# Two-layer transformer trunk with attention, state-scan, MLA mixers and FFN

A Trainium2 kernel in Tile, and a series of changes to it. Each change is traced through the code, then its result is given.

The kernel keeps 1024 features of 768 tokens (512 latent, 256 context) as eight `x` tiles and runs two layers, each with four mixers (`gqa` plain, `gqa` banded with a sink, `scan`, and MLA through `mla_prologue` and `attention`), an output projection and a gated FFN. Most operands are split into a high and a low F32R part, and the matmuls sum the products of those parts in PSUM. `run` interleaves Python generators by weight, so the step counts of the streams fix the order in which the code writes tiles. Most SBUF tiles share the tag `s3` with 41 slots, weights use `w4` with 16, and PSUM has `b2` with 2 buffers of two banks and `b1` with 4 of one bank. The framework derives the semaphores from the tile accesses and gives each tile its slot at its first write.

## The inputs

The reference program's inputs, by name, type and shape:

~~~text
x: float32 [1, 512, 1024]
c: float32 [1, 1024]
ctx: float32 [1, 256, 1024]
c_ctx: float32 [1024]
norm1_w: float32 [2, 1024]
w_mod: float32 [2, 1024, 6144]
b_mod: float32 [2, 6144]
w_in: float32 [2, 1024, 2408]
attn_q_norm: float32 [2, 64]
attn_k_norm: float32 [2, 64]
ssm_conv_w: float32 [2, 768, 3]
ssm_conv_b: float32 [2, 768]
ssm_dt_bias: float32 [2, 2, 4]
ssm_a_log: float32 [2, 2, 4]
ssm_d: float32 [2, 4]
ssm_norm_w: float32 [2, 256]
win_sink: float32 [2, 4]
mla_q_norm: float32 [2, 192]
mla_w_uq: float32 [2, 192, 384]
mla_kv_norm: float32 [2, 128]
mla_w_ukv: float32 [2, 128, 512]
w_out: float32 [2, 1024, 1024]
norm2_w: float32 [2, 1024]
ffn_w_up: float32 [2, 1024, 5632]
ffn_conv_w: float32 [2, 2816, 3]
ffn_conv_b: float32 [2, 2816]
ffn_w_down: float32 [2, 2816, 1024]
final_norm_w: float32 [1024]
~~~

## The kernel

This version passes the check below. Parts that the changes do not touch are left out, as marked.

~~~python
from contextlib import ExitStack
import numpy as np
import concourse.bass as bass
import concourse.tile as tile
from concourse import mybir
from concourse._compat import with_exitstack
F32 = mybir.dt.float32
F32R = mybir.dt.float32r
BF16 = mybir.dt.bfloat16
I32 = mybir.dt.int32
AF = mybir.ActivationFunctionType
ALU = mybir.AluOpType
AX = mybir.AxisListType
D = 1024
SEQ = 512
CTX = 256
TOK = SEQ + CTX
DEPTH = 2
KD = D // 128
D_FF = 2816
NJ = D_FF // 128
HD = 64
GRID_W = 64
THETA = 10000.0
EPS = 1e-6
NEG = -1e30
QS = HD ** -0.5
DS = 96 ** -0.5
GROUPS = (2, 4, 6, 8, 10, 12, 14, 16, 19)
LOOK = 3
AHEAD = 10
NA, NC, NS = 0, 0, 12
WY = 4
WA, WC, WM, WD = 0.3, 0.3, 1.0, 1.0
N_S3 = 41
N_W4 = 16
N_TINY = 27
SD = (1, 3)
STEP = 256
NP1 = 8
WP = 0.3
WQ, DQ = 0, 0
V0, V1, HC = 3, 0, 12
TK = 2
POOLK = (1, 3, 5, 7)
UPS = [(j, i) for j in range(NJ) for i in (1, 0)]
LASTM = 4
HA, HB = 0, 2
H2 = [(slice(0, 256), 0), (slice(256, SEQ), 0)]
LAT = slice(0, SEQ)
CT = slice(SEQ, TOK)
SEG = [LAT, CT]
SEGW = [SEQ, CTX]
LC = [(LAT, 0), (CT, 1)]
PARTS = [
    ("n1", 8), ("n2", 8), ("bmod", 48), ("qn", 1), ("kn", 1), ("scw", 18), ("scb", 6), ("snw", 2),
    ("sd", 2), ("mqn", 2), ("mkn", 1), ("fcw", 66), ("fcb", 22), ("sink", 4), ("dtb", 8), ("alog", 8),
]
POFF = {}
# ... lines 60 to 63 left out
NPAR = _o
CONSTS = [("ident", 128), ("ones", 128), ("sel", 2), ("fnw", 8), ("cosA", 512), ("sinA", 512), ("cosM", 512),
          ("sinM", 512), ("uf", 128), ("ub", 128), ("bones", 128)]
N_CON0 = 266
COFF = {}
# ... lines 69 to 72 left out
NCON = _o
SWAP16 = [(i + 16) % 32 for i in range(32)]
SWAP8 = [(i // 16) * 16 + (i + 8) % 16 for i in range(32)]
T_AQ, T_AK, T_CQ, T_CK, T_Z, T_X, T_B, T_C, T_DQ, T_DX, T_DKV = 0, 2, 3, 5, 6, 8, 10, 12, 14, 15, 16
NT_IN = 17
@with_exitstack
def trunk(ctx: ExitStack, tc: tile.TileContext, a, out):
    nc = tc.nc
    pe, act, dve, pool = nc.tensor, nc.scalar, nc.vector, nc.gpsimd
    P1 = ctx.enter_context(tc.tile_pool(name="keep", bufs=1))
    PW = ctx.enter_context(tc.tile_pool(name="work", bufs=2))
    PX = ctx.enter_context(tc.tile_pool(name="spill", bufs=1, space=bass.MemoryType.DRAM))
    xd = PX.tile([128, KD, TOK], F32, name="xd")
    PS = ctx.enter_context(tc.tile_pool(name="ps", bufs=2, space=bass.MemoryType.PSUM))
    def b2(name):
        return PS.tile([128, 1024], F32, tag="b2", name=name, bufs=2)
    def b1(name):
        return PS.tile([128, 512], F32, tag="b1", name=name, bufs=4)
    def acc(name, segs):
        return [b1(name)[:, 0:SEGW[s]] for s in segs]
    def acc2(name, segs):
        t = b2(name)
        return [t[:, SEG[s]] for s in segs]
    def s3(name, dt=F32, shape=(TOK,)):
        n = int(np.prod(shape))
        t = PW.tile([128, TOK], dt, tag="s3", name=name, bufs=N_S3)[:, :n]
        if len(shape) == 2:
            t = t.rearrange("p (a b) -> p a b", b=shape[1])
        elif len(shape) == 3:
            t = t.rearrange("p (a b c) -> p a b c", b=shape[1], c=shape[2])
        return t
    def w4(name, shape=(1024,), dt=F32R):
        n = int(np.prod(shape))
        t = PW.tile([128, 1024], dt, tag="w4", name=name, bufs=N_W4)[:, :n]
        if len(shape) == 2:
            t = t.rearrange("p (a b) -> p a b", b=shape[1])
        elif len(shape) == 3:
            t = t.rearrange("p (a b c) -> p a b c", b=shape[1], c=shape[2])
        return t
    def tiny(name, w=48):
        return PW.tile([128, 48], F32, tag="tiny", name=name, bufs=N_TINY)[:, :w]
    def mm(out, lhsT, rhs, start, stop, **kw):
        pe.matmul(out, lhsT, rhs, start=start, stop=stop, **kw)
    def split(hi, lo, src):
        act.copy(hi, src)
        dve.tensor_tensor(lo, src, hi.bitcast(F32), op=ALU.subtract)
    def psplit(hi, lo, src):
        act.copy(hi, src)
        pool.tensor_tensor(lo, src, hi.bitcast(F32), op=ALU.subtract)
    def run(*streams):
        live = [[g, w, 0.0] for g, w in streams]
        while live:
            s = min(live, key=lambda e: e[2])
            try:
                next(s[0])
                s[2] += 1.0 / s[1]
            except StopIteration:
                live.remove(s)
    def waits(n):
        for _ in range(n):
            yield
    def chain(*gens):
        for g in gens:
            yield from g
    x = []
    def get_x(src, sl=slice(0, TOK), new=True):
        if new:
            x[:] = [s3(f"x{m}") for m in range(KD)]
        for m in range(KD):
            nc.sync.dma_start(x[m][:, sl], src[:, m, sl])
    cT = P1.tile([128, KD, 2], F32, tag="cT", name="cT")
    con = P1.tile([128, NCON], F32, tag="con", name="con")
    par = [P1.tile([128, NPAR], F32, tag=f"par{l}", name=f"par{l}") for l in range(DEPTH)]
    cb = P1.tile([128, 3, 128], BF16, tag="cb", name="cb")
    nc.sync.dma_start(cT, a["cT"])
    nc.sync.dma_start(par[0], a["par"][0])
    nc.sync.dma_start(con[:, :N_CON0], a["con"][:, :N_CON0])
    def C(n):
        o, w = COFF[n]
        return con[:, o:o + w]
    def par_at(l, n, i=0, w=1):
        o, _ = POFF[n]
        return par[l][:, o + i:o + i + w]
    ident, ones, bones = C("ident"), C("ones"), C("bones")
    cact = P1.tile([128, KD, 32], F32, tag="cact", name="cact")
    dve.memset(cact, 0.0)
    act.activation(cact[:, :, 0:2], cT, AF.Silu)
    mod = [P1.tile([128, 2, 48], F32, tag=f"mod{l}", name=f"mod{l}") for l in range(DEPTH)]
    def mod_chunks(l, chs):
        for ch in chs:
            ps = b1("psm")
            for c in range(2):
                for q in range(2):
                    wm = w4("wm", (4, 256), F32)
                    nc.sync.dma_start(wm, a["wmod"][l, 2 * ch + c, q])
                    for g in range(4):
                        mm(ps[32 * g:32 * g + 32, 256 * c:256 * c + 256], cact[:, 4 * q + g, :], wm[:, g, :], q == 0, q == 1,
                           tile_position=(0, 32 * g))
                yield
            row = s3("mrow", F32, (512,))
            act.copy(row, ps)
            for i in range(4):
                mm(ps[:, 2 * i:2 * i + 2], row[:, 128 * i:128 * i + 128], C("sel"), True, True)
            dve.tensor_tensor(
                mod[l][:, :, 4 * ch:4 * ch + 4], ps[:, 0:8].rearrange("p (i t) -> p t i", t=2),
                par_at(l, "bmod", 4 * ch, 4).unsqueeze(1).to_broadcast([128, 2, 4]), op=ALU.add)
            yield
    def mod_pool(l, chs):
        for hc in [2 * ch + c for ch in chs for c in range(2)]:
            accs = s3("macc", F32, (2, 256))
            for q in range(2):
                wm = w4("wm", (4, 256), F32)
                nc.sync.dma_start(wm, a["wmod"][l, hc, q])
                for g in range(4):
                    first = q == 0 and g == 0
                    tmp = accs if first else s3("mtmp", F32, (2, 256))
                    for t in range(2):
                        pool.tensor_scalar(tmp[:, t], wm[:, g], cact[:, 4 * q + g, t:t + 1], 1.0, op0=ALU.mult, op1=ALU.mult)
                    if not first:
                        pool.tensor_tensor(accs, accs, tmp, op=ALU.add)
                    yield
            ps = b1("psm")
            for t in range(2):
                for i in range(2):
                    mm(ps[:, 2 * t + i:2 * t + i + 1], accs[:, t, 128 * i:128 * i + 128], ones[:, 0:1], True, True)
            dve.tensor_tensor(
                mod[l][:, :, 2 * hc:2 * hc + 2], ps[:, 0:4].rearrange("p (t i) -> p t i", i=2),
                par_at(l, "bmod", 2 * hc, 2).unsqueeze(1).to_broadcast([128, 2, 2]), op=ALU.add)
            yield
    def load_w(src, n=KD * 128):
        raw = w4("raw", (1024,), F32)[:, :n]
        nc.sync.dma_start(raw, src)
        hl = (w4("whi")[:, :n], w4("wlo")[:, :n])
        split(*hl, raw)
        return hl
# ... lines 208 to 222 left out
    def rstd_cols(ps, n, w):
        y = tiny("ny", w)
        for _ in rstd_steps(ps, n, w, y):
            pass
        return y
# ... lines 228 to 239 left out
    def tok_sums(ps, sqs, segs, rhs, w=1):
        for s in segs:
            for j in range(SEG[s].start // 128, SEG[s].stop // 128):
                for i, (sq, r) in enumerate(sqs):
                    mm(ps[:, w * j:w * j + w], sq[:r, 128 * j:128 * j + 128], rhs[:r, :], i == 0, i == len(sqs) - 1)
    class Norm:
        def __init__(self, parts, mods=None, srcs=()):
            self.parts, self.mods, self.srcs, self.ps, self.hls = parts, mods, srcs, None, None
            self.sq, self.hi, self.lo, self.t, self.gens = {}, [], [], {}, []
        def prefetch(self):
            self.hls = [load_w(src) for src in self.srcs]
        def start(self, i, wait=0):
            self.gens.append(self.stats(i, wait))
        def tick(self, n=1):
            for _ in range(n):
                if self.gens and next(self.gens[0], self) is self:
                    self.gens.pop(0)
        def drain(self):
            while self.gens:
                self.tick()
# ... lines 260 to 295 left out
        def first(self, i, k):
            sl, s = self.parts[i]
            if i == 0 and k % 4 == 0:
                self.scales(k // 4)
            t = s3("ht")[:, :sl.stop - sl.start]
            dve.scalar_tensor_tensor(t, x[k][:, sl], self.sct[:, s, k:k + 1], self.ps[:, sl], op0=ALU.mult, op1=ALU.mult)
            self.t[i, k] = t
# ... lines 303 to 323 left out
        def load():
            if norm.hls is None:
                norm.prefetch()
            return norm.hls
# ... lines 328 to 373 left out
    def gemm(items):
        posts = []
        def step():
            for g in list(posts):
                if next(g, posts) is posts:
                    posts.remove(g)
        w = items[0][0]()
        for i, (_, begin, *late) in enumerate(items):
            late = late[0] if late else 0
            quanta, post = begin(w)
            for q, _ in enumerate(quanta):
                if q == late and i + 1 < len(items):
                    w = items[i + 1][0]()
                step()
                yield
            if next(post, posts) is not posts:
                posts.append(post)
        while posts:
            step()
            yield
# ... lines 394 to 407 left out
    def mixers(l, norm, halfway, mods):
# ... lines 409 to 412 left out
        QW = TOK if wc else SEQ
        def in_tile(t, segs, post, mw=128):
            def begin(hl):
                take, rest = post()
                return dense(take, hl, h, segs, mw, STEP), rest
            return (lambda: load_w(a["win"][l, t]), begin)
        def rope(dst, src, cos, sin, mask, rows=slice(0, 128)):
            sh = s3("rsh")
            dve.stream_shuffle(sh[rows, LAT], src[rows, LAT], mask)
            dve.tensor_tensor(dst[rows, LAT], src[rows, LAT], cos[rows], op=ALU.mult)
            pool.tensor_tensor(sh[rows, LAT], sh[rows, LAT], sin[rows], op=ALU.mult)
            dve.tensor_tensor(dst[rows, LAT], dst[rows, LAT], sh[rows, LAT], op=ALU.add)
        class Half:
            def __init__(self, prep, score, todo, vhl, yf, hh, tok0, sink, ctxq):
                self.__dict__.update(locals())
        def scores(hf, qi):
# ... lines 429 to 456 left out
            return p, n, t0
        def turn(hf, qi, got):
            p, n, t0 = got
            if qi == 0 and not hf.ctxq:
# ... lines 461 to 480 left out
        def values(hf):
            yp = b1("psy")
            vhl = hf.vhl()
            def pr(i, kt, c0, c1):
                if hf.ctxq:
                    return hf.pb[:, i, kt, c0:c1]
                return hf.pa[i][:, kt, c0:c1] if kt < 4 else hf.pb[:, i, kt - 4, c0:c1]
# ... lines 488 to 494 left out
            t = PW.tile([64, 256], F32, tag="yt", name="yt", bufs=1)
            act.copy(t, yp[64:128, 0:256])
            dve.tensor_tensor(hf.yf()[64 * hf.hh:64 * hf.hh + 64, hf.tok0:hf.tok0 + 256], yp[0:64, 0:256], t, op=ALU.add)
        def attention(halves):
            units = []
            for hf in halves:
                units += [(hf, 0)] if hf.ctxq else [(hf, 0), (hf, 1)]
            got = {}
            n = len(units)
            for i in range(n + LOOK + 1):
                for j in range(i, min(n, i + AHEAD + 1)):
                    units[j][0].prep()
                if i < n:
                    got[i] = scores(*units[i])
                j = i - LOOK - 1
                if j >= 0 and (j + 1 == n or units[j + 1][1] == 0):
                    values(units[j][0])
                j = i - LOOK
                if 0 <= j < n:
                    turn(*units[j], got.pop(j))
                yield
        ALL6 = [(j, j, 0, 256) for j in range(6)]
        CTX2 = [(0, 4, 0, 256), (1, 5, 0, 256)]
        def once(f):
            box = []
            def g():
                if not box:
                    box.append(f())
                return box[0]
            return g
        def gqa(q, k, vt, sinkp, banded, ys):
            kmap = [(0, 256, 0), (512, 256, 256), (256, 256, 512)] if banded else [(0, TOK, 0)]
            cpos = 256 if banded else 512
            pos = (0, 1, 4, 5)
            halves = []
            for kv in range(2):
                r0 = slice(64 * kv, 64 * kv + 64)
                def get_kv(r0=r0, kv=kv):
                    kh, kl = s3("kh", F32R), s3("kl", F32R)
                    for s0, n, d0 in kmap:
                        for r in (slice(0, 64), slice(64, 128)):
                            act.copy(kh[r, d0:d0 + n], k[r0, s0:s0 + n])
                        for r in (slice(0, 64), slice(64, 128)):
                            pool.tensor_tensor(kl[r, d0:d0 + n], k[r0, s0:s0 + n], kh[r0, d0:d0 + n].bitcast(F32),
                                              op=ALU.subtract)
                    vhl = s3("vhl", F32R, (6, 128))
                    psplit(vhl[:, :, 0:64], vhl[:, :, 64:128], vt[:, :, 64 * kv:64 * kv + 64])
                    ys.append(s3("yf"))
                    return kh, kl, vhl, ys[-1]
                get_kv = once(get_kv)
                for hh in range(2):
                    hd = 2 * kv + hh
                    rh = slice(64 * hh, 64 * hh + 64)
                    rl = slice(64 - 64 * hh, 128 - 64 * hh)
                    def get_q(kv=kv, rh=rh, rl=rl):
                        qh = s3("qh", F32R)
                        act.copy(qh[rh, :QW], q[kv][rh, :QW])
                        pool.tensor_tensor(qh[rl, :QW], q[kv][rh, :QW], qh[rh, :QW].bitcast(F32), op=ALU.subtract)
                        return qh
                    get_q = once(get_q)
                    def prep(get_kv=get_kv, get_q=get_q):
                        get_kv()
                        get_q()
                    def sink(hd=hd):
                        return None if sinkp is None else (sinkp[0][:, hd:hd + 1], sinkp[1][:, hd:hd + 1])
                    def sc_mm(ps, q0, c0, w, masks=(), get_kv=get_kv, get_q=get_q, rh=rh):
                        kh, kl = get_kv()[:2]
                        qh = get_q()
                        qs = slice(q0, q0 + 128)
                        for o in range(0, w, 512):
                            n = min(512, w - o)
                            mm(ps[:, o:o + n], qh[:, qs], kh[:, c0 + o:c0 + o + n], True, False)
                            ms = [m for m in masks if o <= m[1] < o + n]
                            mm(ps[:, o:o + n], qh[rh, qs], kl[rh, c0 + o:c0 + o + n], False, not ms)
                            for i, (mi, mo) in enumerate(ms):
                                mm(ps[:, mo:mo + 128], cb[:, 0, :], cb[:, mi, :], False, i == len(ms) - 1)
                    def vhl(get_kv=get_kv):
                        return get_kv()[2]
                    def yf(get_kv=get_kv):
                        return get_kv()[3]
                    for hb in range(2):
                        def score(ps, qi, hb=hb, sc_mm=sc_mm):
                            i = 2 * hb + qi
                            if not banded:
                                sc_mm(ps, 128 * i, 0, TOK)
                                return TOK, 0
                            t0, t1 = ((0, 4), (0, 5), (1, 6), (2, 6))[i]
                            masks = []
                            if i > 0:
                                masks.append((1, (pos[i - 1] - t0) * 128))
                            if i < 3:
                                masks.append((2, (pos[i + 1] - t0) * 128))
                            sc_mm(ps, 128 * i, 128 * t0, 128 * (t1 - t0), masks)
                            return 128 * (t1 - t0), t0
                        if banded:
# ... lines 590 to 595 left out
                        else:
                            todo = ALL6
                        halves.append(Half(prep, score, todo, vhl, yf, hh, 256 * hb, sink, False))
                    if wc:
                        def score(ps, qi, sc_mm=sc_mm):
                            sc_mm(ps, 512 + 128 * qi, cpos, CTX)
                        halves.append(Half(prep, score, CTX2, vhl, yf, hh, SEQ, sink, True))
            return attention(halves)
        qn = tiny("qn", 1)
        dve.tensor_scalar(qn, par_at(l, "qn"), QS, None, op0=ALU.mult)
        def a_post(dst, w, segs):
            def post():
                sq, qw = s3("sq"), s3("qw")
                def take(s, p):
                    act.activation(sq[:, SEG[s]], p, AF.Square)
                    act.activation(qw[:, SEG[s]], p, AF.Copy, scale=w)
                return take, rest(sq, qw)
            def rest(sq, qw):
                pn = b1("psn")
                tok_sums(pn, [(sq, 128)], segs, bones[:, 0:128:64], 2)
                y = rstd_cols(pn, HD, 12 if len(segs) > 1 else 8)
                rope(dst, qw, C("cosA"), C("sinA"), SWAP16)
                yield
                yield
# ... lines 620 to 633 left out
            def load():
                if j == 0:
                    vta.append(s3("vta", F32, (6, 128)))
                    vtc.append(s3("vtc", F32, (6, 128)))
                    box[:] = [(k0, k1, load_w(a["wv"][l][:, 264 * k0:264 * k1], (k1 - k0) * 264))
                              for k0, k1 in ((0, 3), (3, 6), (6, 8))]
# ... lines 640 to 650 left out
                def post():
                    act.copy(vta[0][:, j, :], pv[:, 0:128])
                    act.copy(vtc[0][:, j, :], pv[:, 128:256])
                    dve.tensor_copy(dtr[:, j, :], pv[:, 256:264])
                    yield
# ... lines 656 to 658 left out
        def c_post(sc, segs, box):
            def post():
                dst = s3("cqk")
                box.append(dst)
                qw = s3("qw", F32, (SEQ,))
                def take(s, p):
                    act.activation(dst[:, CT] if s else qw, p, AF.Copy, scale=sc)
                return take, rest(dst, qw)
            def rest(dst, qw):
                rope(dst, qw, C("cosA"), C("sinA"), SWAP16)
                yield
            return post
# ... lines 671 to 673 left out
        def d_post(box, segs, r, then=None):
            def post():
                box.append(s3("dlow"))
                t = box[-1]
                def take(s, p):
                    act.copy(t[0:r, SEG[s]], p[0:r])
                return take, then() if then else iter(())
            return post
        def norm_split(srcs, n, segs, res):
            W = TOK if len(segs) > 1 else SEQ
# ... lines 684 to 712 left out
        def kv_then():
            yield from norm_split([(dkv[0], 128, par_at(l, "mkn"))], 128, both, ckv)
# ... lines 715 to 719 left out
        def x_post(i, segs):
            W = TOK if len(segs) > 1 else SEQ
            def post():
                c = s3("cv")
                def take(s, p):
                    b, e, w = SEG[s].start, SEG[s].stop, SEGW[s]
                    act.activation(c[:, b:e], p, AF.Identity, bias=hw[:, 18 + i:19 + i], scale=hw[:, 3 * i + 1:3 * i + 2])
                    dve.scalar_tensor_tensor(c[:, b + 1:e], p[:, 0:w - 1], hw[:, 3 * i:3 * i + 1], c[:, b + 1:e],
                                             op0=ALU.mult, op1=ALU.add)
                    dve.scalar_tensor_tensor(c[:, b:e - 1], p[:, 1:w], hw[:, 3 * i + 2:3 * i + 3], c[:, b:e - 1],
                                             op0=ALU.mult, op1=ALU.add)
                return take, rest(c)
            def rest(c):
                dst, th = s3(f"xbc{i}"), s3("th")
                xbc.append(dst)
                act.activation(th[:, :W], c[:, :W], AF.Tanh)
                dve.scalar_tensor_tensor(dst[:, :W], th[:, :W], 1.0, c[:, :W], op0=ALU.add, op1=ALU.mult)
                yield
            return post
        def z_post():
            zs.append(s3("zs"))
            zh, th = s3("zh"), s3("th")
            def take(s, p):
                act.activation(th[:, SEG[s]], p, AF.Tanh, scale=0.5)
                act.activation(zh[:, SEG[s]], p, AF.Copy, scale=0.5)
            return take, z_rest(zh, th)
        def z_rest(zh, th):
            dve.scalar_tensor_tensor(zs[-1][:, :QW], th[:, :QW], 1.0, zh[:, :QW], op0=ALU.add, op1=ALU.mult)
            yield
# ... lines 749 to 754 left out
        def c8(t):
            return t.rearrange("p (c e) -> p c e", e=8)
        def dch(t):
            return t.rearrange("p (d c h) -> p d c h", d=2, c=6)
        def cdh(t):
            return t.rearrange("p (c d h) -> p d c h", c=6, d=2)
        def col(t, d, c):
            return t[:, 24 * d + 4 * c:24 * d + 4 * c + 4]
        def scan():
            xs, bm, cm = xbc[0:2], xbc[2:4], xbc[4:6]
            v, e_, s_, r_, s2 = (tiny(n) for n in ("dtv", "dte", "dts", "dtp", "dt2"))
# ... lines 766 to 800 left out
            def xt(c):
                return xtk[c // 3][:, c % 3, :]
            def bt(c):
                return btk[c // 3][:, c % 3, :]
            def hs(c, d):
                return hin[2 * d + c // 3][:, c % 3, :]
# ... lines 807 to 915 left out
            yield
            y = tiny("ny", QW // 128)
            for i, _ in enumerate(rstd_steps(pn, 256, QW // 128, y)):
                if i % 4 == 3:
                    yield
# ... lines 921 to 923 left out
            for t in range(2):
                for s, r in zip(qsegs, rs):
                    dve.scalar_tensor_tensor(y_b[t][:, SEG[s]], y_b[t][:, SEG[s]], par_at(l, "snw", t), r, op0=ALU.mult,
                                             op1=ALU.mult)
            yield
        y_d = []
        mla_halves = []
        def mla_prologue():
            wq = [w4("wq", (2, 512)) for _ in range(2)]
            for i, (r, nm) in enumerate(((128, "wuqa"), (64, "wuqb"))):
                wr = w4("raw", (1024,), F32)
                nc.sync.dma_start(wr[:r, :384], a[nm][l])
                split(wq[0][:r, i, :384], wq[1][:r, i, :384], wr[:r, :384])
            wr = w4("raw", (1024,), F32)
            nc.sync.dma_start(wr[:, :512], a["wukv"][l])
            wk = w4("wk", (2, 512))
            split(wk[:, 0], wk[:, 1], wr[:, :512])
            yield
            (ckh, ckl), cqs = ckv[0], d_low
            vd = [s3("vd", F32R, (6, 128)) for _ in range(4)]
            for j in range(6):
                ps = b1("psv")
                sl = slice(128 * j, 128 * j + 128)
                for jj, (hh, wi) in enumerate(((ckh, 0), (ckl, 0), (ckh, 1))):
                    mm(ps[:, 0:256], hh[:, sl], wk[:, wi, 256:512], jj == 0, jj == 2)
                for hd in range(4):
                    split(vd[hd][:, j, 0:64], vd[hd][:, j, 64:128], ps[:, 64 * hd:64 * hd + 64])
                yield
            def up_q(t):
                ps = acc("psq", qsegs)
                for i, r in ((0, 128), (1, 64)):
                    for jj, (wi, lo) in enumerate(((0, 0), (0, 1), (1, 0))):
                        for s, p in zip(qsegs, ps):
                            mm(p, wq[wi][:r, i, 128 * t:128 * t + 128], cqs[i][lo][:r, SEG[s]], i == 0 and jj == 0,
                               i == 1 and jj == 2)
                return ps
            ps = up_q(2)
            qr, qrw = s3("qr"), s3("qrw", F32, (SEQ,))
            act.copy(qrw, ps[0])
            rope(qr, qrw, C("cosM"), C("sinM"), SWAP8)
            if wc:
                act.copy(qr[:, CT], ps[1])
            yield
            halves = mla_halves
            for pr in range(2):
                def get_pair(pr=pr):
                    qps = up_q(pr)
                    r = []
                    for hh in range(2):
                        hd = 2 * pr + hh
                        rh = slice(64 * hh, 64 * hh + 64)
                        qh_, ql_ = s3("dqh", F32R), s3("dql", F32R)
                        for s, p in zip(qsegs, qps):
                            split(qh_[0:64, SEG[s]], ql_[0:64, SEG[s]], p[rh])
                        q4 = qr[32 * hd:32 * hd + 32, :QW]
                        act.copy(qh_[64:96, :QW], q4)
                        dve.tensor_tensor(ql_[64:96, :QW], q4, qh_[64:96, :QW].bitcast(F32), op=ALU.subtract)
                        r.append([qh_, ql_])
                    kps = acc("psk", both)
                    for jj, (wi, hh) in enumerate(((0, ckh), (0, ckl), (1, ckh))):
                        for s, p in zip(both, kps):
                            mm(p, wk[:, wi, 128 * pr:128 * pr + 128], hh[:, SEG[s]], jj == 0, jj == 2)
                    for hh in range(2):
                        rh = slice(64 * hh, 64 * hh + 64)
                        kh_, kl_ = s3("dkh", F32R), s3("dkl", F32R)
                        for s, p in zip(both, kps):
                            split(kh_[0:64, SEG[s]], kl_[0:64, SEG[s]], p[rh])
                        psplit(kh_[64:96], kl_[64:96], kr[0][64:96])
                        r[hh] += [kh_, kl_]
                    y_d.append(s3("yf"))
                    return r, y_d[-1]
                get_pair = once(get_pair)
                for hh in range(2):
                    hd = 2 * pr + hh
                    def sc_mm(ps, q0, segs, get_pair=get_pair, hh=hh):
                        qh_, ql_, kh_, kl_ = get_pair()[0][hh]
                        qs = slice(q0, q0 + 128)
                        for jj, (q_, k_) in enumerate(((qh_, kh_), (ql_, kh_), (qh_, kl_))):
                            for o, sl in segs:
                                mm(ps[:, o:o + sl.stop - sl.start], q_[0:96, qs], k_[0:96, sl], jj == 0, jj == 2)
                    def yf(get_pair=get_pair):
                        return get_pair()[1]
                    def vhl(hd=hd):
                        return vd[hd]
                    def no_sink():
                        return None
                    for hb in range(2):
                        def score(ps, qi, hb=hb, sc_mm=sc_mm):
                            sc_mm(ps, 256 * hb + 128 * qi, ((0, LAT), (512, CT)))
                            return TOK, 0
                        halves.append(Half(get_pair, score, ALL6, vhl, yf, hh, 256 * hb, no_sink, False))
                    if wc:
                        def score(ps, qi, sc_mm=sc_mm):
                            sc_mm(ps, 512 + 128 * qi, ((0, CT),))
                        halves.append(Half(get_pair, score, CTX2, vhl, yf, hh, SEQ, no_sink, True))
            yield
        nsink = tiny("nsink", 4)
        dve.tensor_scalar(nsink, par_at(l, "sink", 0, 4), -1.0, None, op0=ALU.mult)
        y_a, y_c = [], []
        run((gemm(a_items + v_items), 1.0))
        def some_mods(n):
            for _ in range(min(n, len(mods))):
                i, hc = mods.pop(0)
                yield from mod_chunks(i, [hc])
        run((gqa(aq, ak, vta[0], None, False, y_a), 1.0), (gemm(c_items), 0.3), (some_mods(NA), WA))
        run((gqa(cq, ck[0], vtc[0], (par_at(l, "sink", 0, 4), nsink), True, y_c), 1.0),
            (gemm(d_items + b_items), 1.5), (some_mods(NC), WC))
        yhi, ylo = [], []
        def y_split(ys):
            for y in ys:
                yhi.append(s3("yhi", F32R))
                ylo.append(s3("ylo", F32R))
                psplit(yhi[-1][:, :QW], ylo[-1][:, :QW], y[:, :QW])
                yield
        def late():
            yield from waits(WY)
            yield from y_split(y_a + y_b + y_c)
        run((chain(scan(), late()), 1.0), (chain(some_mods(NS), mla_prologue(), attention(mla_halves)), WM))
        for y in y_d:
            yhi.append(s3("yhi", F32R))
            ylo.append(s3("ylo", F32R))
            split(yhi[-1][:, :QW], ylo[-1][:, :QW], y[:, :QW])
        get_x(a["xT"] if l == 0 else xd, slice(0, QW))
        norm2 = Norm(LC if wc else H2, (l, "n2", 4, 3), [a["wup"][l, j, i] for j, i in UPS[:3]])
        def out_tile(m, hl, sl, s, tick=False):
            ps = b1("pso")[:, :sl.stop - sl.start]
            for k in range(KD):
                if tick:
                    norm2.tick()
                for j, (wi, hh) in enumerate(((0, yhi), (0, ylo), (1, yhi))):
                    mm(ps, hl[wi][:, k * 128:k * 128 + 128], hh[k][:, sl], k == 0 and j == 0, k == KD - 1 and j == 2)
            dve.scalar_tensor_tensor(x[m][:, sl], ps, mod[l][:, s, 16 + m:17 + m], x[m][:, sl], op0=ALU.mult, op1=ALU.add)
            norm2.square(m, sl, pool)
        hls = {}
        def get_hl(m):
            if m < KD and m not in hls:
                hls[m] = load_w(a["wout"][l, m])
        for m in range(LASTM):
            get_hl(m)
            get_hl(m + 1)
            for sl, s in (LC if wc else LC[:1]):
                out_tile(m, hls[m], sl, s)
        for m in range(LASTM, KD):
# ... lines 1067 to 1075 left out
    def ffn(l, norm, nxt, pool_chs):
        wc = l < DEPTH - 1
        segs = [0, 1] if wc else [0]
        W = TOK if wc else SEQ
        h = (norm.hi, norm.lo)
        def down(us, hls, last):
            for ss in ([[p] for p in nxt.parts] if last else [LC[:len(segs)]]):
                for m in range(KD):
                    if last:
                        ps = [b1("psd")[:, :ss[0][0].stop - ss[0][0].start]]
                    else:
                        ps = acc2("psd", segs)
# ... lines 1088 to 1118 left out
            def rest(c):
                act.activation(c[:, :W], c[:, :W], AF.Silu)
                yield
            return post
        def up(j):
            def post():
                def take(s, p):
                    c = cs[j][:, SEG[s]]
                    dve.tensor_tensor(c, c, p, op=ALU.mult)
                return take, rest()
            def rest():
                c = cs.pop(j)
                u = (s3("uhi", F32R), s3("ulo", F32R))
                split(u[0][:, :W], u[1][:, :W], c[:, :W])
                us.append(u)
                yield
            return post
        def up_item(j, i, post):
            def begin(hl):
                take, rest = post()
                return dense(take, hl, h, segs), rest
            return (lambda: load_w(a["wup"][l, j, i])), begin
        def down_item(j0, j1):
            def load():
                return [load_w(a["wdn"][l, j]) for j in range(j0, j1)]
            def begin(hls):
                return down(us[j0:j1], hls, j1 == NJ), iter(())
            return load, begin
        def post_of(j, i):
            return gate(j) if i else up(j)
# ... lines 1149 to 1157 left out
    def first_srcs(l):
        return [a["win"][l, t] for t in (T_AQ, T_AQ + 1, T_AK)]
    norm = Norm(LC, (0, "n1", 1, 0), first_srcs(0))
    chunks = mod_chunks(0, (2, 0, 3, 1))
    def one(n=1):
        for _ in range(3 * n):
            next(chunks)
    def ctx_sq():
        for m in range(KD):
            norm.square(m, CT, dve)
    x[:] = [s3(f"x{m}") for m in range(KD)]
    if V0 == 0:
        one(2)
        get_x(a["xT"], LAT, False)
    elif V0 == 1:
        one()
        get_x(a["xT"], LAT, False)
        one()
    elif V0 == 2:
        get_x(a["xT"], LAT, False)
        one(2)
    elif V0 == 3:
        one()
        get_x(a["xT"], LAT, False)
    if V1 == 0:
        norm.prefetch()
# ... lines 1184 to 1191 left out
    if V1 == 2:
        norm.prefetch()
    get_x(a["xT"], CT, False)
    ctx_sq()
    norm.start(1)
    def halfway(k):
        if k == HA:
            for _ in range(3):
                next(chunks)
        if k == HB:
            for _ in chunks:
                pass
            for t, src in ((con[:, N_CON0:], a["con"][:, N_CON0:]), (cb, a["cb"]), (par[1], a["par"][1])):
                t0 = t[:, 0, 0:1] if t is cb else t[:, 0:1]
                dve.tensor_copy(t0, mod[0][:, 0, HC:HC + 1])
                nc.sync.dma_start(t, src)
    for l in range(DEPTH):
        if l:
            for m in range(KD):
                nc.sync.dma_start(xd[:, m, LAT], x[m][:, LAT])
        mods = [(l, ch) for ch in range(4, 12)] if l == 0 else [(l, ch) for ch in range(12 - NP1, 12)]
        pool_chs = [2, 3, 0, 1, *range(4, 12 - NP1)] if l + 1 < DEPTH else []
        norm = mixers(l, norm, None if l else halfway, mods)
        nxt = Norm(LC, (l + 1, "n1", 1, 0), first_srcs(l + 1)) if l + 1 < DEPTH else Norm(H2)
        ffn(l, norm, nxt, pool_chs)
        norm = nxt
    for i, (sl, _) in enumerate(norm.parts):
        norm.drain()
        if i == 0:
            norm.start(1)
        for m in range(0, KD, 2):
            norm.tick(4)
            o = s3("o", F32, (2, CTX))
            for e in range(2):
                dve.scalar_tensor_tensor(o[:, e], x[m + e][:, sl], C("fnw")[:, m + e:m + e + 1], norm.ps[:, sl],
                                         op0=ALU.mult, op1=ALU.mult)
            nc.sync.dma_start(out[m:m + 2, :, sl].rearrange("m p t -> p m t"), o)
def _tables(n, rot_dim):
    rows = n // GRID_W
    row = np.repeat(np.arange(rows, dtype=np.float32), GRID_W)
    col = np.tile(np.arange(GRID_W, dtype=np.float32), rows)
    half = rot_dim // 2
    inv = np.power(np.float32(THETA), -np.arange(0, half, 2, dtype=np.float32) / np.float32(half)).astype(np.float32)
    ar, ac = row[:, None] * inv[None, :], col[:, None] * inv[None, :]
    ang = np.concatenate([ar, ar, ac, ac], axis=-1).astype(np.float32)
    q = rot_dim // 4
    sign = np.where((np.arange(rot_dim) // q) % 2 == 0, -1.0, 1.0).astype(np.float32)
    return np.cos(ang).T.astype(np.float32), (np.sin(ang) * sign).T.astype(np.float32)
def _layout(inp):
    g = {k: np.asarray(v) for k, v in inp.items()}
    f = np.float32
    o = {}
    L = DEPTH
    def kt(w):
        return w.reshape(L, w.shape[1] // 128, 128, w.shape[2])
    xx = np.concatenate([g["x"][0], g["ctx"][0]], axis=0)
    o["xT"] = xx.T.reshape(KD, 128, TOK).transpose(1, 0, 2)
    o["cT"] = np.stack([g["c"][0], g["c_ctx"]], axis=-1).reshape(KD, 128, 2).transpose(1, 0, 2)
    o["wmod"] = g["w_mod"].reshape(L, 2, 4, 128, 24, 256).transpose(0, 4, 1, 3, 2, 5)
    w = g["w_in"]
    aw, bw, cw, dw = np.split(w, [512, 512 + 1032, 512 + 1032 + 512], axis=-1)
    pad = np.zeros((L, D, 32), f)
    cols = np.concatenate([aw[..., :384], cw[..., :384], bw[..., :1024], dw[..., :192], dw[..., 320:352], pad,
                           dw[..., 192:320]], axis=-1)
    o["win"] = cols.reshape(L, KD, 128, NT_IN, 128).transpose(0, 3, 2, 1, 4).reshape(L, NT_IN, 128, 1024)
    v = np.concatenate([aw[..., 384:], cw[..., 384:], bw[..., 1024:]], axis=-1)
    o["wv"] = v.reshape(L, KD, 128, 264).transpose(0, 2, 1, 3).reshape(L, 128, KD * 264)
    o["wout"] = g["w_out"].reshape(L, KD, 128, KD, 128).transpose(0, 3, 2, 1, 4).reshape(L, KD, 128, 1024)
    o["wup"] = g["ffn_w_up"].reshape(L, KD, 128, 2, NJ, 128).transpose(0, 4, 3, 2, 1, 5).reshape(L, NJ, 2, 128, 1024)
    o["wdn"] = g["ffn_w_down"].reshape(L, NJ, 128, D)
    uq = g["mla_w_uq"].reshape(L, 192, 4, 96)
    uq = np.concatenate([uq[..., :64].reshape(L, 192, 256), uq[..., 64:].reshape(L, 192, 128)], axis=-1)
    o["wuqa"], o["wuqb"] = uq[:, :128], uq[:, 128:]
    uk = g["mla_w_ukv"].reshape(L, 128, 4, 128)
    o["wukv"] = np.concatenate([uk[..., :64].reshape(L, 128, 256), uk[..., 64:].reshape(L, 128, 256)], axis=-1)
    p = np.zeros((L, 128, NPAR), f)
    def put(n, arr):
        b, wd = POFF[n]
        p[:, :, b:b + wd] = arr
    def cols_(arr):
        return arr.reshape(L, -1, 128).transpose(0, 2, 1)
    put("n1", cols_(g["norm1_w"]))
    put("n2", cols_(g["norm2_w"]))
    put("bmod", cols_(g["b_mod"]))
    put("qn", np.tile(g["attn_q_norm"], (1, 2))[..., None])
    put("kn", np.tile(g["attn_k_norm"], (1, 2))[..., None])
    put("scw", g["ssm_conv_w"].reshape(L, 6, 128, 3).transpose(0, 2, 1, 3).reshape(L, 128, 18))
    put("scb", cols_(g["ssm_conv_b"]))
    put("snw", cols_(g["ssm_norm_w"]))
# ... lines 1281 to 1284 left out
    put("mkn", cols_(g["mla_kv_norm"]))
    put("fcw", g["ffn_conv_w"].reshape(L, NJ, 128, 3).transpose(0, 2, 1, 3).reshape(L, 128, 3 * NJ))
    put("fcb", cols_(g["ffn_conv_b"]))
    put("sink", g["win_sink"][:, None, :])
    put("dtb", g["ssm_dt_bias"].reshape(L, 1, 8))
    put("alog", g["ssm_a_log"].reshape(L, 1, 8))
    o["par"] = p
    c = np.zeros((128, NCON), f)
    def putc(n, arr):
        b, wd = COFF[n]
        c[:, b:b + wd] = arr
    ca, sa = _tables(SEQ, HD)
    cm, sm = _tables(SEQ, 32)
    putc("cosA", np.tile(ca, (2, 1)))
    putc("sinA", np.tile(sa, (2, 1)))
    putc("cosM", np.tile(cm, (4, 1)))
    putc("sinM", np.tile(sm, (4, 1)))
# ... lines 1302 to 1321 left out
def kernel(**inputs):
# ... lines 1323 to 1327 left out
    for n, v in lay.items():
        arrays[f"in_{n}_dram"] = v
        a[n] = nc.dram_tensor(f"in_{n}_dram", v.shape, mybir.dt.from_np(v.dtype), kind="ExternalInput").ap()
    out = nc.dram_tensor("out_0_dram", (KD, 128, SEQ), F32, kind="ExternalOutput").ap()
# ... lines 1332 to 1337 left out
~~~

## The check

Each version is built for the chip and then run in the instruction-level simulator with its race detector on. The run must end, and the outputs must be finite and agree with the reference within bounds. A version can fail by a data race (a PSUM bank conflict among them), a semaphore race, a deadlock, NaN or inf, wrong values, a read of memory that it has not written, or a refusal by the build. The simulator fills memory that was never written with NaN and refuses most reads of bytes that still belong to an earlier tile. Tile gives a tile its slot at its first write; tiles of one tag take their slots in the order in which the code first writes them, while other ready work may be reordered; a deadlock over slots is found when the kernel is built.

## Change 1, to the kernel above

This one passes the check and is taken as given; a later change starts from it.

~~~diff
--- before.py
+++ after.py
@@ -177,6 +177,25 @@
                 mod[l][:, :, 4 * ch:4 * ch + 4], ps[:, 0:8].rearrange("p (i t) -> p t i", t=2),
                 par_at(l, "bmod", 4 * ch, 4).unsqueeze(1).to_broadcast([128, 2, 4]), op=ALU.add)
             yield
+    def mod_cols(l, s):
+        ps = b1("psm")
+        for k in range(KD):
+            wm = w4("wm", (4, 256), F32)
+            nc.sync.dma_start(wm, a["wmodc"][l, s - 2, k])
+            for g in range(4):
+                mm(ps[32 * g:32 * g + 32, 0:256], cact[:, k, :], wm[:, g, :], k == 0, k == KD - 1, tile_position=(0, 32 * g))
+            if k % 2:
+                yield
+        row = s3("mrow", F32, (256,))
+        act.copy(row, ps[:, 0:256])
+        for i in range(2):
+            pe.transpose(ps[:, 256 + 128 * i:384 + 128 * i], row[:, 128 * i:128 * i + 128], ident)
+        got = ps[:, 256:512].rearrange("p (i g r) -> p i g r", i=2, g=4)
+        dst = mod[l][:, :, 8 * s:8 * s + 8].rearrange("p t (g i) -> p t i g", i=2)
+        bias = par_at(l, "bmod", 8 * s, 8).rearrange("p (g i) -> p i g", i=2)
+        for t in range(2):
+            dve.tensor_tensor(dst[:, t], got[:, :, :, t], bias, op=ALU.add)
+        yield
     def mod_pool(l, chs):
         for hc in [2 * ch + c for ch in chs for c in range(2)]:
             accs = s3("macc", F32, (2, 256))
~~~

## Change 2, on top of change 1

This one passes the check and is taken as given; a later change starts from it.

~~~diff
--- before.py
+++ after.py
@@ -37,7 +37,6 @@
 N_TINY = 27
 SD = (1, 3)
 STEP = 256
-NP1 = 8
 WP = 0.3
 WQ, DQ = 0, 0
 V0, V1, HC = 3, 0, 12
@@ -584,7 +583,7 @@
                             n = min(512, w - o)
                             mm(ps[:, o:o + n], qh[:, qs], kh[:, c0 + o:c0 + o + n], True, False)
                             ms = [m for m in masks if o <= m[1] < o + n]
-                            mm(ps[:, o:o + n], qh[rh, qs], kl[rh, c0 + o:c0 + o + n], False, not ms)
+                            mm(ps[:, o:o + n], qh[:, qs], kl[:, c0 + o:c0 + o + n], False, not ms)
                             for i, (mi, mo) in enumerate(ms):
                                 mm(ps[:, mo:mo + 128], cb[:, 0, :], cb[:, mi, :], False, i == len(ms) - 1)
                     def vhl(get_kv=get_kv):
@@ -984,6 +983,9 @@
                 act.copy(qr[:, CT], ps[1])
             yield
             halves = mla_halves
+            def pad_rows(t, w):
+                pool.tensor_copy(t[96:128, :w].rearrange("p (a b) -> p a b", b=64),
+                                 ident[96:128, 0:64].unsqueeze(1).to_broadcast([32, w // 64, 64]))
             for pr in range(2):
                 def get_pair(pr=pr):
                     qps = up_q(pr)
@@ -992,6 +994,8 @@
                         hd = 2 * pr + hh
                         rh = slice(64 * hh, 64 * hh + 64)
                         qh_, ql_ = s3("dqh", F32R), s3("dql", F32R)
+                        for t in (qh_, ql_):
+                            pad_rows(t, QW)
                         for s, p in zip(qsegs, qps):
                             split(qh_[0:64, SEG[s]], ql_[0:64, SEG[s]], p[rh])
                         q4 = qr[32 * hd:32 * hd + 32, :QW]
@@ -1005,6 +1009,8 @@
                     for hh in range(2):
                         rh = slice(64 * hh, 64 * hh + 64)
                         kh_, kl_ = s3("dkh", F32R), s3("dkl", F32R)
+                        for t in (kh_, kl_):
+                            pad_rows(t, TOK)
                         for s, p in zip(both, kps):
                             split(kh_[0:64, SEG[s]], kl_[0:64, SEG[s]], p[rh])
                         psplit(kh_[64:96], kl_[64:96], kr[0][64:96])
@@ -1019,7 +1025,7 @@
                         qs = slice(q0, q0 + 128)
                         for jj, (q_, k_) in enumerate(((qh_, kh_), (ql_, kh_), (qh_, kl_))):
                             for o, sl in segs:
-                                mm(ps[:, o:o + sl.stop - sl.start], q_[0:96, qs], k_[0:96, sl], jj == 0, jj == 2)
+                                mm(ps[:, o:o + sl.stop - sl.start], q_[:, qs], k_[:, sl], jj == 0, jj == 2)
                     def yf(get_pair=get_pair):
                         return get_pair()[1]
                     def vhl(hd=hd):
@@ -1042,8 +1048,7 @@
         run((gemm(a_items + v_items), 1.0))
         def some_mods(n):
             for _ in range(min(n, len(mods))):
-                i, hc = mods.pop(0)
-                yield from mod_chunks(i, [hc])
+                yield from mod_cols(*mods.pop(0))
         run((gqa(aq, ak, vta[0], None, False, y_a), 1.0), (gemm(c_items), 0.3), (some_mods(NA), WA))
         run((gqa(cq, ck[0], vtc[0], (par_at(l, "sink", 0, 4), nsink), True, y_c), 1.0),
             (gemm(d_items + b_items), 1.5), (some_mods(NC), WC))
@@ -1228,8 +1233,8 @@
         if l:
             for m in range(KD):
                 nc.sync.dma_start(xd[:, m, LAT], x[m][:, LAT])
-        mods = [(l, ch) for ch in range(4, 12)] if l == 0 else [(l, ch) for ch in range(12 - NP1, 12)]
-        pool_chs = [2, 3, 0, 1, *range(4, 12 - NP1)] if l + 1 < DEPTH else []
+        mods = [(l, s) for s in range(2, 6)]
+        pool_chs = [2, 3, 0, 1] if l + 1 < DEPTH else []
         norm = mixers(l, norm, None if l else halfway, mods)
         nxt = Norm(LC, (l + 1, "n1", 1, 0), first_srcs(l + 1)) if l + 1 < DEPTH else Norm(H2)
         ffn(l, norm, nxt, pool_chs)
@@ -1266,7 +1271,9 @@
     xx = np.concatenate([g["x"][0], g["ctx"][0]], axis=0)
     o["xT"] = xx.T.reshape(KD, 128, TOK).transpose(1, 0, 2)
     o["cT"] = np.stack([g["c"][0], g["c_ctx"]], axis=-1).reshape(KD, 128, 2).transpose(1, 0, 2)
-    o["wmod"] = g["w_mod"].reshape(L, 2, 4, 128, 24, 256).transpose(0, 4, 1, 3, 2, 5)
+    wm = g["w_mod"]
+    o["wmod"] = wm[..., :2 * D].reshape(L, 2, 4, 128, 8, 256).transpose(0, 4, 1, 3, 2, 5)
+    o["wmodc"] = wm[..., 2 * D:].reshape(L, KD, 128, 4, 4, 256).transpose(0, 3, 1, 2, 4, 5)
     w = g["w_in"]
     aw, bw, cw, dw = np.split(w, [512, 512 + 1032, 512 + 1032 + 512], axis=-1)
     pad = np.zeros((L, D, 32), f)
~~~

## Change 3, to the kernel above

~~~diff
--- before.py
+++ after.py
@@ -557,7 +557,7 @@
                         get_q()
                     def sink(hd=hd):
                         return None if sinkp is None else (sinkp[0][:, hd:hd + 1], sinkp[1][:, hd:hd + 1])
-                    def sc_mm(ps, q0, c0, w, masks=(), get_kv=get_kv, get_q=get_q, rh=rh):
+                    def sc_mm(ps, q0, c0, w, masks=(), get_kv=get_kv, get_q=get_q):
                         kh, kl = get_kv()[:2]
                         qh = get_q()
                         qs = slice(q0, q0 + 128)
@@ -565,7 +565,7 @@
                             n = min(512, w - o)
                             mm(ps[:, o:o + n], qh[:, qs], kh[:, c0 + o:c0 + o + n], True, False)
                             ms = [m for m in masks if o <= m[1] < o + n]
-                            mm(ps[:, o:o + n], qh[rh, qs], kl[rh, c0 + o:c0 + o + n], False, not ms)
+                            mm(ps[:, o:o + n], qh[:, qs], kl[:, c0 + o:c0 + o + n], False, not ms)
                             for i, (mi, mo) in enumerate(ms):
                                 mm(ps[:, mo:mo + 128], cb[:, 0, :], cb[:, mi, :], False, i == len(ms) - 1)
                     def vhl(get_kv=get_kv):
@@ -965,6 +965,9 @@
                 act.copy(qr[:, CT], ps[1])
             yield
             halves = mla_halves
+            def pad_rows(t, w):
+                pool.tensor_copy(t[96:128, :w].rearrange("p (a b) -> p a b", b=64),
+                                 ident[96:128, 0:64].unsqueeze(1).to_broadcast([32, w // 64, 64]))
             for pr in range(2):
                 def get_pair(pr=pr):
                     qps = up_q(pr)
@@ -973,6 +976,8 @@
                         hd = 2 * pr + hh
                         rh = slice(64 * hh, 64 * hh + 64)
                         qh_, ql_ = s3("dqh", F32R), s3("dql", F32R)
+                        for t in (qh_, ql_):
+                            pad_rows(t, QW)
                         for s, p in zip(qsegs, qps):
                             split(qh_[0:64, SEG[s]], ql_[0:64, SEG[s]], p[rh])
                         q4 = qr[32 * hd:32 * hd + 32, :QW]
@@ -986,6 +991,8 @@
                     for hh in range(2):
                         rh = slice(64 * hh, 64 * hh + 64)
                         kh_, kl_ = s3("dkh", F32R), s3("dkl", F32R)
+                        for t in (kh_, kl_):
+                            pad_rows(t, TOK)
                         for s, p in zip(both, kps):
                             split(kh_[0:64, SEG[s]], kl_[0:64, SEG[s]], p[rh])
                         psplit(kh_[64:96], kl_[64:96], kr[0][64:96])
~~~

The change makes the second score matmul of `gqa` read all rows of `qh` and `kl`, and fills rows 96 to 127 of the MLA query and key tiles through `pad_rows`. Two things are to be checked: whether both halves of `qh` and `kl` are written and their added product belongs in the score, and whether the `pad_rows` writes leave slot order and rows 0 to 95 intact.

`get_q` writes `qh[rh, :QW]` with the high part of the query and `qh[rl, :QW]` with the low part, 64 rows each. `get_kv` writes `kh` and `kl` on both row halves for every entry of `kmap`, which covers columns 0 to 767. The first matmul sums qhi·khi and qlo·khi; the second now sums qhi·klo and qlo·klo. Together they are the product (qhi+qlo)(khi+klo), so the added term belongs to the score and every row read is written. The body of `sc_mm` no longer names `rh`.

`pad_rows` writes rows 96 to 127, while the splits and copies write 0 to 63 and 64 to 95. The MLA matmuls still read `q_[0:96, qs]` and `k_[0:96, sl]`, so the padding reaches no score. Widths 768 and 512 divide by 64, and the GpSimd copy stays within SBUF.

First writes under `s3` still run `qh_`, `ql_` per head, then `kh_`, `kl_`. Taking a slot before the PSUM sums are ready takes it from no tile ahead, and tiles behind could not pass anyway, so no new circle forms.

Verdict: it passes the check.

Result: the version passed the check.

## Change 4, to the kernel above

~~~diff
--- before.py
+++ after.py
@@ -1000,7 +1000,7 @@
                         qs = slice(q0, q0 + 128)
                         for jj, (q_, k_) in enumerate(((qh_, kh_), (ql_, kh_), (qh_, kl_))):
                             for o, sl in segs:
-                                mm(ps[:, o:o + sl.stop - sl.start], q_[0:96, qs], k_[0:96, sl], jj == 0, jj == 2)
+                                mm(ps[:, o:o + sl.stop - sl.start], q_[:, qs], k_[:, sl], jj == 0, jj == 2)
                     def yf(get_pair=get_pair):
                         return get_pair()[1]
                     def vhl(hd=hd):
~~~

The change makes the MLA score matmuls read all 128 rows of the query and key tiles instead of rows 0 to 95. Two things are to be checked: whether rows 96 to 127 of `qh_`, `ql_`, `kh_` and `kl_` are written before `sc_mm` reads them, and whether the products of those rows add exactly zero to the scores in `ps`.

`get_pair` fills the query tiles with `split(qh_[0:64, SEG[s]], ql_[0:64, SEG[s]], p[rh])` and with the copy and subtraction into rows 64 to 95. The key tiles get the same split and `psplit(kh_[64:96], kl_[64:96], kr[0][64:96])`. That is 64 + 32 = 96 rows of a 128-row `s3` tile. At `jj == 0` the pair is `(qh_, kh_)`, and `q_[:, qs]` reads 32 further rows of `dqh`. Their bytes still belong to the tile that held this one of the 41 slots before, so the simulator refuses the read at the first MLA score.

The keys have the same hole, a second fault in the same matmul. In the order of the chip the query comes first: it is the stationary operand, which the Trainium skill's page "TensorE: Matmul & The Clock Gate" has loaded into the array before the moving one streams.

Neither factor of rows 96 to 127 is set to zero, and the contraction adds all 128 rows. A chip would add leftover times leftover to `ps`, so the scores would be wrong there as well.

Verdict: it reads memory that it has not written, or goes out of bounds.

Result: the version read memory that it had not written, or went out of bounds.

~~~text
RuntimeError: Attempt to read data for sbuf tensor dqh_4586 (id: 592) accessed memory that's potentially conflicting with
  - z_4357 (line 98, id: 575)
~~~

## Change 5, on top of change 2

~~~diff
--- before.py
+++ after.py
@@ -575,7 +575,7 @@
                         get_q()
                     def sink(hd=hd):
                         return None if sinkp is None else (sinkp[0][:, hd:hd + 1], sinkp[1][:, hd:hd + 1])
-                    def sc_mm(ps, q0, c0, w, masks=(), get_kv=get_kv, get_q=get_q, rh=rh):
+                    def sc_mm(ps, q0, c0, w, masks=(), get_kv=get_kv, get_q=get_q):
                         kh, kl = get_kv()[:2]
                         qh = get_q()
                         qs = slice(q0, q0 + 128)
@@ -1009,8 +1009,6 @@
                     for hh in range(2):
                         rh = slice(64 * hh, 64 * hh + 64)
                         kh_, kl_ = s3("dkh", F32R), s3("dkl", F32R)
-                        for t in (kh_, kl_):
-                            pad_rows(t, TOK)
                         for s, p in zip(both, kps):
                             split(kh_[0:64, SEG[s]], kl_[0:64, SEG[s]], p[rh])
                         psplit(kh_[64:96], kl_[64:96], kr[0][64:96])
~~~

The change drops the `pad_rows` calls on `kh_` and `kl_`, keeps those on `qh_` and `ql_`, and removes the `rh` default from `sc_mm` in `gqa`. Two things are to be checked: whether rows 96 to 127 of `kh_` and `kl_` are written before the full-height MLA matmuls read them, and whether the body of `sc_mm` in `gqa` no longer uses `rh`.

`kh_, kl_ = s3("dkh", F32R), s3("dkl", F32R)` is now followed directly by the split into rows 0 to 63 and by `psplit(kh_[64:96], kl_[64:96], kr[0][64:96])`, which makes 96 rows. In the version it starts from, `pad_rows(t, TOK)` wrote the other 32. The MLA `sc_mm` takes `k_[:, sl]`, all 128 rows. Its first product, `jj == 0`, pairs `qh_` with `kh_`. `qh_` is complete: 32 padded rows, 64 from the split and 32 from the copy. Rows 96 to 127 of `dkh` still carry bytes of the tile that used this `s3` slot earlier, so the simulator refuses the read there. `kl_` has the same gap but is first used at `jj == 2`.

The query rows opposite the gap hold `ident[96:128, 0:64]`, an off-diagonal block of the identity and therefore zero. On a chip finite leftovers would add nothing; what is broken is the simulator's rule.

In `gqa`, the body of `sc_mm` indexes `qh[:, qs]` and `kl[:, c0 + o:c0 + o + n]` and does not use `rh`, so dropping that default is harmless. The version fails on the keys.

Verdict: it reads memory that it has not written, or goes out of bounds.

Result: the version read memory that it had not written, or went out of bounds.

~~~text
RuntimeError: Attempt to read data for sbuf tensor dkh_4559 (id: 590) accessed memory that's potentially conflicting with
  - xbc5_3517 (line 97, id: 469)
~~~

## Change 6, on top of change 3

~~~diff
--- before.py
+++ after.py
@@ -991,8 +991,6 @@
                     for hh in range(2):
                         rh = slice(64 * hh, 64 * hh + 64)
                         kh_, kl_ = s3("dkh", F32R), s3("dkl", F32R)
-                        for t in (kh_, kl_):
-                            pad_rows(t, TOK)
                         for s, p in zip(both, kps):
                             split(kh_[0:64, SEG[s]], kl_[0:64, SEG[s]], p[rh])
                         psplit(kh_[64:96], kl_[64:96], kr[0][64:96])
@@ -1007,7 +1005,7 @@
                         qs = slice(q0, q0 + 128)
                         for jj, (q_, k_) in enumerate(((qh_, kh_), (ql_, kh_), (qh_, kl_))):
                             for o, sl in segs:
-                                mm(ps[:, o:o + sl.stop - sl.start], q_[0:96, qs], k_[0:96, sl], jj == 0, jj == 2)
+                                mm(ps[:, o:o + sl.stop - sl.start], q_[:, qs], k_[:, sl], jj == 0, jj == 2)
                     def yf(get_pair=get_pair):
                         return get_pair()[1]
                     def vhl(hd=hd):
~~~

The change drops the `pad_rows` calls on `kh_` and `kl_` and makes the MLA score matmuls read all 128 rows of the query and key tiles. Two things are to be checked: whether rows 96 to 127 of `kh_` and `kl_` hold written data of their own tile when `sc_mm` reads them, and whether the padded rows of `qh_` and `ql_` make those rows add zero.

The writers left for the key tiles are `split(kh_[0:64, SEG[s]], kl_[0:64, SEG[s]], p[rh])`, over both segments, and `psplit(kh_[64:96], kl_[64:96], kr[0][64:96])`. They cover rows 0 to 95 of all 768 columns. The reader is now `k_[:, sl]`, with `sl` either `LAT` or `CT`, so each score matmul streams 128 rows. At `jj == 0` the operands are `qh_` and `kh_`. The query passes, because `pad_rows(t, QW)` wrote its rows 96 to 127 over every column that `qs` can name. The key does not: 32 rows of `dkh` still belong to an earlier tile of the `s3` slot, and the simulator refuses that read. `kl_`, short of the same rows, would come up only at `jj == 2`.

Each of the three products, `(qh_, kh_)`, `(ql_, kh_)` and `(qh_, kl_)`, has a padded query as one factor. The padding is `ident[96:128, 0:64]`, columns away from the diagonal of those rows, so it is zero. Zero times a finite leftover adds nothing, and a chip would not be harmed by it; a zero factor does not make unwritten bytes readable under the check.

Verdict: it reads memory that it has not written, or goes out of bounds.

Result: the version read memory that it had not written, or went out of bounds.

~~~text
RuntimeError: Attempt to read data for sbuf tensor dkh_4614 (id: 596) accessed memory that's potentially conflicting with
  - ec_4268 (line 98, id: 565)
~~~
